# A change to a kernel

A Trainium2 kernel in raw Bass. Each change is traced through the code before it is run; then its result is given, and at the end why.

## The inputs

From the reference program:

~~~python
D_MODEL = 2048
BATCH = 1
SEQ = 512
DEPTH = 1
CONV_WIDTH = D_MODEL // 2
CONV_K = 3
MLSTM_WIDTH = D_MODEL - CONV_WIDTH
MLSTM_HEADS = 4
MLSTM_V = MLSTM_WIDTH // MLSTM_HEADS
MLSTM_QK = MLSTM_V // 2
MLSTM_CHUNK = 64
N_GATE_COLS = 2 * 2 * MLSTM_HEADS
IN_SIZES = [CONV_WIDTH, CONV_WIDTH, CONV_WIDTH,
            MLSTM_HEADS * MLSTM_QK, MLSTM_HEADS * MLSTM_QK,
            MLSTM_WIDTH, MLSTM_WIDTH, N_GATE_COLS]
IN_COLS = sum(IN_SIZES)
PEER_HEADS = 8
N_KEYS = 128
N_EXPERTS = N_KEYS * N_KEYS
PEER_TOPK = 16
PEER_KEY_DIM = 256
PEER_BLOCK = 128
LN_EPS = 1e-5
ALPHA = (2 * DEPTH) ** 0.25
BETA = (8 * DEPTH) ** -0.25
kernel_name = 'hybrid_conv_mlstm_peer_deepnorm_adaln'
_drawn_inputs = setup_inputs
def setup_inputs(seed: int = 0) -> dict:
    key = jax.random.key(seed)
    ks = jax.random.split(key, 20)
    D = D_MODEL
    nrm = lambda k, shape, std: jax.random.normal(k, shape, jnp.float32) * std
    f_bias = jnp.linspace(3.0, 6.0, MLSTM_HEADS)
    gate_offset = jnp.tile(jnp.stack([jnp.zeros(MLSTM_HEADS), f_bias])[None], (2, 1, 1)).reshape(N_GATE_COLS)
    b_in = nrm(ks[5], (DEPTH, IN_COLS), 0.02).at[:, -N_GATE_COLS:].add(gate_offset)
    return {
        'x': nrm(ks[0], (BATCH, SEQ, D), 1.0),
        'c': nrm(ks[1], (BATCH, D), 1.0),
        'w_ada': nrm(ks[2], (DEPTH, D, 6 * D), D ** -0.5),
        'b_ada': nrm(ks[3], (DEPTH, 6 * D), 0.02),
        'w_in': nrm(ks[4], (DEPTH, D, IN_COLS), D ** -0.5),
        'b_in': b_in,
        'conv_w': nrm(ks[6], (DEPTH, CONV_K, CONV_WIDTH), CONV_K ** -0.5),
        'conv_b': nrm(ks[7], (DEPTH, CONV_WIDTH), 0.02),
        'mlstm_norm_w': 1.0 + nrm(ks[8], (DEPTH, MLSTM_WIDTH), 0.02),
        'w_out': nrm(ks[9], (DEPTH, D, D), BETA * D ** -0.5),
        'ln1_w': 1.0 + nrm(ks[10], (DEPTH, D), 0.02),
        'ln1_b': nrm(ks[11], (DEPTH, D), 0.02),
        'peer_wq': nrm(ks[12], (DEPTH, D, PEER_HEADS * PEER_KEY_DIM), D ** -0.5),
        'peer_subkeys': nrm(ks[13], (DEPTH, PEER_HEADS, 2, N_KEYS, PEER_KEY_DIM // 2), (PEER_KEY_DIM // 2) ** -0.5),
        'peer_u': nrm(ks[14], (DEPTH, N_EXPERTS, D), D ** -0.5),
        'peer_v': nrm(ks[15], (DEPTH, N_EXPERTS, D), BETA),
        'ln2_w': 1.0 + nrm(ks[16], (DEPTH, D), 0.02),
        'ln2_b': nrm(ks[17], (DEPTH, D), 0.02),
    }
def setup_inputs(seed=0):
    import zlib
    import numpy as np
    out = dict(_drawn_inputs(seed))
    spreads = {}
    factors = {'conv_b': 3.76, 'mlstm_norm_w': 6.079, 'ln2_w': 2.894, 'ln2_b': 2.826}
    for name, (base, spread) in spreads.items():
        noise = np.random.default_rng([zlib.crc32(name.encode()), seed]).standard_normal(out[name].shape)
        drawn = base * np.exp(spread * noise) if base else spread * noise
        out[name] = __import__('jax').numpy.asarray(drawn.astype(out[name].dtype))
    for name, factor in factors.items():
        out[name] = (out[name] * factor).astype(out[name].dtype)
    return out
~~~

## The kernel

This version passes the check below. Parts that the changes do not touch are left out, as marked.

~~~python
from contextlib import ExitStack
import numpy as np
import concourse.bass as bass
from concourse import mybir
ALU = mybir.AluOpType
ACT = mybir.ActivationFunctionType
F32 = mybir.dt.float32
F32R = mybir.dt.float32r
U32 = mybir.dt.uint32
AX_X = mybir.AxisListType.X
P = 128
T = 512
NT = T // P
D = 2048
KD = D // P
CH = 512
MT = CH // P
SLABS = 4
HEADS, DK, DV = 4, 128, 256
CONV = 1024
GATE_COL = 6144
PH, TOPK, NK = 8, 16, 128
G_TOK = 4
G_SLOTS = 4
NE = NK * NK
ET = NE // P
LN_EPS = 1e-5
LOWEST = float(np.finfo(np.float32).min)
SH1, SC1, G1, SH2, SC2, G2 = (KD * i for i in range(6))
GB_CH, GC_CH, HIN_CH, Q_CH, V_CH, O_CH = 0, 2, 4, 6, 8, 10
J_V, J_CONV, J_O, J_OUT, J_WQ = 2, 4, 10, 12, 16
ADA_FIRST = 8
ADA_ALL = 24
class Tally:
    def __init__(self, eng, sem):
        self.eng, self.sem, self.base, self.k = eng, sem, 0, 0
    def loop(self, i, per):
        self.start, self.per = self.base + self.k, per
        self.base, self.k = i * per + self.start, 0
    def end(self, rounds):
        assert self.k == self.per, (self.k, self.per)
        self.base, self.k = self.start + rounds * self.per, 0
    def mark(self, ins):
        ins.then_inc(self.sem, 1)
        self.k += 1
    def settle(self):
        self.eng.wait_ge(self.sem, self.base + self.k)
    def link(self, ins):
        self.mark(ins)
        self.settle()
def build_layer(nc, x, c, w_ada, b_ada, w_in, b_in, conv_w, conv_b, mlstm_norm_w, w_out, ln1_w, ln1_b,
                peer_wq, peer_subkeys, peer_u, peer_v, ln2_w, ln2_b, out, alpha):
    with ExitStack() as ctx:
        def at(name, shape, offset, dt=F32):
            return nc.alloc_sbuf_tensor_at(name, shape, dt, offset=offset)
        def sem(name):
            return ctx.enter_context(nc.semaphore(name))
        KB = 1024
# ... lines 59 to 67 left out
        def const(name, shape, dt=F32):
            t = at(name, shape, o_const[0], dt)
            n = 4
            for m in shape[1:]:
                n *= m
            o_const[0] += (n + 31) // 32 * 32
            return t
# ... lines 75 to 83 left out
        CONV_W, CONV_B = 32, 56
# ... lines 85 to 94 left out
        H0 = W1 + 33024
# ... lines 96 to 131 left out
        def scratch(name, shape, dt=F32):
            t = at(name, shape, pick[0], dt)
            n = 4
            for m in shape[1:]:
                n *= m
            pick[0] += (n + 31) // 32 * 32
            return t
        ws = scratch("ws", [P, 2, NK])
        ws2 = scratch("ws2", [P, 2, NK])
        top_s = scratch("top_s", [P, 2, TOPK])
        top_i = scratch("top_i", [P, 2, TOPK], U32)
        top_f = scratch("top_f", [P, 2, TOPK])
        cand = scratch("cand", [P, TOPK, TOPK])
        cand2 = scratch("cand2", [P, TOPK, TOPK])
        best_s = scratch("best_s", [P, TOPK])
        best_c = scratch("best_c", [P, TOPK], U32)
        best_j = scratch("best_j", [P, 2, TOPK], U32)
        best_f = scratch("best_f", [P, 2, TOPK])
        hot = scratch("hot", [P, 2, TOPK, TOPK])
        neg_max = scratch("neg_max", [P, PH])
        g_exp = scratch("g_exp", [P, PH, TOPK])
        g_sum = scratch("g_sum", [P, PH])
        g_inv = scratch("g_inv", [P, PH])
        picks = scratch("picks", [P, 3, PH, TOPK])
        G_BATCH = 64
        STEPS_AT = [(5, 10, KD)] * 4 + [(10, KD)] * 2 + [(), ()]
        STEPS = G_BATCH // G_TOK
        assert sum(len(at_k) for at_k in STEPS_AT) == STEPS
        gates_sb = at("gates_sb", [P, NK, G_BATCH], W1)
        hot2 = [at(f"hot2_{i}", [P, G_TOK, NK], H0 + 8 * KB * i, F32R) for i in range(G_SLOTS)]
        hot1 = [at(f"hot1_{i}", [P, G_TOK, 2, NK], H0 + 8 * KB * i + 2 * KB, F32R) for i in range(G_SLOTS)]
        one_hot1 = [at(f"one_hot1_{i}", [P, G_TOK, NK], H0 + 8 * KB * i + 6 * KB) for i in range(G_SLOTS)]
        h_stage = at("h_stage", [P, T], H0 + 32 * KB)
        by_pick = at("by_pick", [P, 3, T + 2 * G_TOK], H0 + 36 * KB)
        a_hi = [at(f"a_hi{i}", [P, 4, T], o_u + 8 * KB * i, F32R) for i in range(2)]
        a_lo = [at(f"a_lo{i}", [P, 4, T], o_u + 16 * KB + 8 * KB * i, F32R) for i in range(2)]
        h_in = [at(f"h_in{i}", [P, 4, T], H0 + 8 * KB * i) for i in range(2)]
        g_in = [at(f"g_in{i}", [P, 4, T], H0 + 16 * KB + 8 * KB * i) for i in range(2)]
        y_acc = at("y_acc", [P, NT, D], W1)
        x1 = at("x1", [P, NT, D], o_u + 32 * KB)
        g2_row = at("g2_row", [P, D], H0 + 34 * KB)
        ln2w_row = at("ln2w_row", [P, D], H0)
        ln2b_row = at("ln2b_row", [P, D], H0 + 16 * KB)
        ps = ctx.enter_context(nc.psum_tensor("ps", [P, 8, CH], F32))
        def batch_slice(q):
            return gates_sb[:, :, q * G_TOK:(q + 1) * G_TOK].rearrange("p a t -> p t a")
        def step_part(s):
            return ps[:, 6:8, :].rearrange("p b (t s a) -> p (b t) s a", s=2, a=NK)[:, :, s, :]
        x1_dram = nc.dram_tensor("x1_scratch", [T, D], F32, kind="Internal").ap()
        h_dram = nc.dram_tensor("h_scratch", [NE, T], F32, kind="Internal").ap()
        g_dram = nc.dram_tensor("g_scratch", [NE, T], F32, kind="Internal").ap()
        x_v = x.rearrange("b (n p) d -> p (b n) d", p=P)
        out_v = out.rearrange("b (n p) d -> p (b n) d", p=P)
        x1_v = x1_dram.rearrange("(n p) d -> p n d", p=P)
        ada_v = w_ada[0].rearrange("(k p) n -> p k n", p=P)
        win_v = w_in[0].rearrange("(k p) n -> p k n", p=P)
        wout_v = w_out[0].rearrange("(k p) n -> p k n", p=P)
        wq_v = peer_wq[0].rearrange("(k p) n -> p k n", p=P)
        pu_v = peer_u[0].rearrange("(e p) (k n) -> p e k n", p=P, n=CH)
        pv_v = peer_v[0].rearrange("(e p) n -> p e n", p=P)
        h_v = h_dram.rearrange("(e p) t -> p e t", p=P)
        g_v = g_dram.rearrange("(e p) t -> p e t", p=P)
        def row(v, lo, n):
            return v[0, lo:lo + n].partition_broadcast(P)
# ... lines 196 to 236 left out
        e_made = sem("e_made")
        p_made = sem("p_made")
        hd_out = sem("hd_out")
        hd_kept = sem("hd_kept")
        conv_done = sem("conv_done")
        yhi_made = sem("yhi_made")
        ylo_made = sem("ylo_made")
        o_added = sem("o_added")
        o_sigd = sem("o_sigd")
        y_gated = sem("y_gated")
        y_turned = sem("y_turned")
        ym_hi = sem("ym_hi")
        ym_lo = sem("ym_lo")
        diag_made = sem("diag_made")
        row_made = sem("row_made")
        row_kept = sem("row_kept")
        x1_made = sem("x1_made")
        x1_out = sem("x1_out")
        sk_turned = sem("sk_turned")
        sk_kept = sem("sk_kept")
        sc_made = sem("sc_made")
        sc_kept = sem("sc_kept")
        u_turned = sem("u_turned")
        eu_hi = sem("eu_hi")
        eu_lo = sem("eu_lo")
        u_done = sem("u_done")
        h_made = sem("h_made")
        h_out = sem("h_out")
        gexp_asked = sem("gexp_asked")
        gexp_made = sem("gexp_made")
        picked = sem("picked")
        pick_turned = sem("pick_turned")
        pick_kept = sem("pick_kept")
        one_hot_made = sem("one_hot_made")
        hot_made = sem("hot_made")
        hot_lo_made = sem("hot_lo_made")
        g_done = sem("g_done")
        g_hi_kept = sem("g_hi_kept")
        g_kept = sem("g_kept")
        g_out = sem("g_out")
        batch_out = sem("batch_out")
        hg_in = [sem(f"hg_in{i}") for i in range(2)]
        a_mul = sem("a_mul")
        ahi_made = sem("ahi_made")
        alo_made = sem("alo_made")
        v_done = sem("v_done")
        v_free = sem("v_free")
        x1_back = sem("x1_back")
        out_made = sem("out_made")
        out_sent = sem("out_sent")
        dve_order = sem("dve_order")
        paced = sem("paced")
        act_order = sem("act_order")
        pool_order = sem("pool_order")
        NC = 20
        NB = ET // 4
        block = ctx.enter_context(nc.Block())
        @block.sync
        def _(sp):
            def load(s, src):
                sp.dma_start(raw[s][:, :, :], src).then_inc(slab_in[s], 16)
# ... lines 298 to 305 left out
            def projection(j, src, col, ada):
                for s in range(SLABS):
                    sp.wait_ge(ada_read, j * 4 + (4 * ADA_FIRST - 4 + s + 1))
                    load(s, src[:, 4 * s:4 * s + 4, bass.ds(col, CH)])
                for s in range(SLABS):
                    sp.wait_ge(lo_made, j * 4 + (s + 1))
                    load(s, ada_v[:, 4 * s:4 * s + 4, bass.ds(ada * CH, CH)])
            with sp.Fori(0, 4, 1) as i:
                projection(i, win_v, (i + Q_CH) * CH, i + ADA_FIRST)
            with sp.Fori(0, 2, 1) as i:
                for r, first in enumerate((HIN_CH, GC_CH, GB_CH)):
                    projection(i * 3 + (J_CONV + r), win_v, (i + first) * CH, i * 3 + (J_CONV + r + ADA_FIRST))
            with sp.Fori(0, 2, 1) as i:
                projection(i + J_O, win_v, (i + O_CH) * CH, i + (J_O + ADA_FIRST))
            with sp.Fori(0, 4, 1) as i:
                projection(i + J_OUT, wout_v, i * CH, i + (J_OUT + ADA_FIRST))
            for s in range(SLABS):
                sp.wait_ge(ada_read, 4 * ADA_ALL - 4 + s + 1)
                load(s, wq_v[:, 4 * s:4 * s + 4, 0:CH])
            with sp.Fori(1, 4, 1) as i:
                for s in range(SLABS):
                    sp.wait_ge(lo_made, i * 4 + (4 * (J_WQ - 1) + s + 1))
                    load(s, wq_v[:, 4 * s:4 * s + 4, bass.ds(i * CH, CH)])
            for s in range(SLABS):
                sp.wait_ge(lo_made, 4 * (NC - 1) + s + 1)
                load(s, pu_v[:, s, :, :])
            with sp.Fori(1, NB, 1) as b:
                for s in range(SLABS):
                    sp.wait_ge(u_turned, b * 8 + (2 * s - 6))
                    load(s, pu_v[:, b * 4 + s, :, :])
            def load_hg(b, i, stored):
                if stored is not None:
                    sp.wait_ge(alo_made, stored)
                sp.dma_start(h_in[i][:, :, :], h_v[:, bass.ds(b * 4, 4), :]).then_inc(hg_in[i], 16)
                sp.dma_start(g_in[i][:, :, :], g_v[:, bass.ds(b * 4, 4), :]).then_inc(hg_in[i], 16)
            sp.wait_ge(h_out, 16 * 96)
            sp.wait_ge(g_out, 32 * T // G_BATCH)
            sp.wait_ge(hot_made, T // G_TOK + 2)
            sp.wait_ge(hot_lo_made, T // G_TOK + 2)
            load_hg(0, 0, None)
            load_hg(1, 1, None)
            for s in range(SLABS):
                sp.wait_ge(u_turned, 2 * (ET - 4 + s + 1))
                load(s, pv_v[:, 0:4, s * CH:s * CH + CH])
            for s in range(SLABS):
                sp.wait_ge(lo_made, 4 * NC + s + 1)
                load(s, pv_v[:, 4:8, s * CH:s * CH + CH])
            with sp.Fori(1, NB // 2, 1) as r:
                for i in range(2):
                    sp.wait_ge(h_out, r * 128 + (64 * i + 64))
                    load_hg(r * 2 + i, i, r * 2 + (i - 1))
                    for s in range(SLABS):
                        sp.wait_ge(lo_made, r * 8 + (4 * i + 4 * NC - 4 + s + 1))
                        load(s, pv_v[:, bass.ds((r * 2 + i) * 4, 4), s * CH:s * CH + CH])
            for n in range(NT):
                sp.wait_ge(out_made, n + 1)
                sp.dma_start(out_v[:, n, :], x1[:, n, :]).then_inc(out_sent, 16)
            sp.wait_ge(out_sent, 16 * NT)
            sp.wait_ge(x1_out, 16 * NT)
        @block.gpsimd
        def _(pool):
            order = Tally(pool, pool_order)
            order.mark(pool.memset(ident[:, :], 0.0))
            order.mark(pool.memset(ones[:, :], 1.0))
            order.mark(pool.memset(sel[:, :, :], 0.0))
            order.mark(pool.memset(gate_b[:, :], 0.0))
            order.settle()
            order.mark(pool.affine_select(out=ident[:, :], in_=ident[:, :], compare_op=ALU.not_equal, fill=1.0,
                                          base=0, pattern=[[-1, P]], channel_multiplier=1))
            order.mark(pool.affine_select(out=mask_fwd[:, :], in_=ones[:, :], compare_op=ALU.is_ge, fill=0.0,
                                          base=0, pattern=[[1, P]], channel_multiplier=-1))
            order.mark(pool.affine_select(out=mask_bwd[:, :], in_=ones[:, :], compare_op=ALU.is_ge, fill=0.0,
                                          base=0, pattern=[[-1, P]], channel_multiplier=1))
            order.mark(pool.affine_select(out=sel[:, :, :], in_=sel[:, :, :], compare_op=ALU.not_equal, fill=1.0,
                                          base=0, pattern=[[-1, HEADS], [0, P]], channel_multiplier=1))
            order.mark(pool.iota(iota[:, :], [[1, P]], base=0, channel_multiplier=0,
                                 allow_small_or_imprecise_dtypes=True))
            order.settle()
            pool.sem_inc(const_made, 1)
            for g in range(4):
                pool.dma_start(gate_b[32 * g:32 * g + HEADS, :],
                               b_in[0, GATE_COL + HEADS * g:GATE_COL + HEADS * (g + 1)].unsqueeze(1)
                               ).then_inc(gate_b_in, 16)
            def ada_add(a, acc):
                pool.wait_ge(ada_read, a * 4 + 4)
                pool.tensor_tensor(acc[:, 0:2, :], acc[:, 0:2, :], acc[:, 2:4, :], ALU.add).then_inc(ada_half, 1)
                pool.wait_ge(ada_half, a + 1)
                pool.tensor_tensor(acc[:, 0, :], acc[:, 0, :], acc[:, 1, :], ALU.add).then_inc(ada_added, 1)
            with pool.Fori(0, ADA_FIRST // 2, 1) as i:
                for k in range(2):
                    ada_add(i * 2 + k, ada_acc[k])
            with pool.Fori(ADA_FIRST, ADA_FIRST + J_CONV, 1) as a:
                ada_add(a, ada_acc[0])
            with pool.Fori(0, 2, 1) as i:
                for r in range(3):
                    ada_add(i * 3 + (ADA_FIRST + J_CONV + r), ada_acc[0])
                for m in range(MT):
                    pool.wait_ge(yhi_made, i * MT + (m + 1))
                    pool.tensor_tensor(yc_lo[:, i * MT + m, :], conv_h[:, m, :],
                                       yc_hi[:, i * MT + m, :].bitcast(F32), ALU.subtract).then_inc(ylo_made, 1)
            with pool.Fori(ADA_FIRST + J_O, ADA_ALL, 1) as a:
                ada_add(a, ada_acc[0])
            def store_h(i):
                pool.wait_ge(h_made, i + 1)
                pool.dma_start(h_v[:, i, :], h_stage[:, :]).then_inc(h_out, 16)
            with pool.Fori(0, 32, 1) as i:
                store_h(i)
            def store_gates(b):
                pool.wait_ge(g_kept, b * STEPS + (STEPS + 1))
                for h in range(2):
                    keys = slice(h * NK // 2, (h + 1) * NK // 2)
                    pool.dma_start(g_dram.rearrange("(a b) t -> b a t", b=P)[:, keys, bass.ds(b * G_BATCH, G_BATCH)],
                                   gates_sb[:, keys, :]).then_inc(g_out, 16)
            def step_rows(b, q):
                i = q % G_SLOTS
                pool.wait_ge(one_hot_made, b * STEPS + (q + 1))
                pool.tensor_tensor(hot1[i][:, :, 1, :], one_hot1[i][:, :, :],
                                   step_lo[:, i, :].unsqueeze(2).to_broadcast([P, G_TOK, NK]), ALU.mult
                                   ).then_inc(hot_lo_made, 1)
            step_rows(0, 0)
            step_rows(0, 1)
            with pool.Fori(0, T // G_BATCH, 1) as b:
                q = 0
                for i in range(8):
                    for _k in STEPS_AT[i]:
                        step_rows(b, q + 2)
                        q += 1
                    store_h(b * 8 + (32 + i))
                    if i == 5:
                        store_gates(b)
                pool.wait_ge(g_out, b * 32 + 32)
                pool.sem_inc(batch_out, 1)
            pool.wait_ge(g_out, 32 * T // G_BATCH)
            pool.memset(y_acc[:, :, :], 0.0).then_inc(y_zero, 1)
            with pool.Fori(96, ET, 1) as i:
                store_h(i)
        @block.scalar
        def _(act):
            order = Tally(act, act_order)
            act.dma_start(c_rows[:, :], c.rearrange("b (k p) -> (b k) p", p=P)).then_inc(small_in, 16)
            act.dma_start(ada_rows[:, :], b_ada[0].rearrange("(k p) -> k p", p=P)).then_inc(small_in, 16)
            act.dma_start(vec_rows[0:32, :], b_in[0, 0:32 * P].rearrange("(k p) -> k p", p=P)).then_inc(small_in, 16)
            act.dma_start(vec_rows[32:56, :], conv_w[0].rearrange("w (k p) -> (w k) p", p=P)).then_inc(small_in, 16)
            act.dma_start(vec_rows[56:64, :], conv_b[0].rearrange("(k p) -> k p", p=P)).then_inc(small_in, 16)
            act.wait_ge(small_in, 80)
            act.activation(c_sig[:, :], c_rows[:, :], ACT.Sigmoid).then_inc(silu_made, 1)
            def root(n, width):
                act.wait_ge(sqrt_asked, n)
                act.activation(rstd[:, 0:width], rstd[:, 0:width], ACT.Sqrt).then_inc(sqrt_made, 1)
            def split_u(r, scale, shift):
                act.wait_ge(mod_ready, r + 1)
                with act.Fori(0, KD // 4, 1) as i:
                    order.loop(i, 2)
                    for k in range(4):
                        if k % 2:
                            act.wait_ge(x_turned, i * 4 + (KD * r + k + 1))
                            act.wait_ge(ulo_made, i * 4 + (KD * r + k + 1))
                            order.link(act.activation(u_f[k][:, :], ps[:, 4 + k, :], ACT.Identity,
                                                      scale=mod[:, bass.ds(i * 4 + (scale + k), 1)],
                                                      bias=mod[:, bass.ds(i * 4 + (shift + k), 1)]))
                        else:
                            act.wait_ge(uf_made, i * 2 + (KD // 2 * r + k // 2 + 1))
                        act.activation(u_hi[:, i * 4 + k, :], u_f[k][:, :], ACT.Copy).then_inc(uhi_made, 1)
                    order.end(KD // 4)
            def hi(s, loaded, used, count):
                act.wait_ge(slab_in[s], loaded)
                act.wait_ge(used, count)
                act.activation(w_hi[s % 2][:, :, :], raw[s][:, :, :], ACT.Copy).then_inc(hi_made, 1)
            def chunk(j, loaded, loaded_next):
                hi(1, loaded, tile_done, 1 + j * 4)
                hi(2, loaded, slab_used, j * 3 + 1)
                hi(3, loaded, slab_used, j * 3 + 2)
                if loaded_next is not None:
                    hi(0, loaded_next, slab_used, j * 3 + 3)
            def paired(j):
                chunk(j, j * 32 + 16 * (ADA_FIRST + 1), j * 32 + 16 * (ADA_FIRST + 3))
# ... lines 482 to 525 left out
            for k in range(8):
                act.wait_ge(y_turned, k + 1)
                act.activation(u_hi[:, k, :], ps[:, 4 + k % 4, :], ACT.Copy).then_inc(ym_hi, 1)
            act.dma_start(ln1w_row[:, :], row(ln1_w, 0, D)).then_inc(rows_in, 16)
            act.dma_start(ln1b_row[:, :], row(ln1_b, 0, D)).then_inc(rows_in, 16)
            for n in range(NT):
                act.dma_start(xz[:, n, :], x_v[:, n, :]).then_inc(x_in, 16)
            with act.Fori(0, 3, 1) as i:
                paired(i + J_OUT)
            first_wq = 16 * (ADA_FIRST + 2 * J_WQ + 1)
            chunk(J_WQ - 1, first_wq - 32, first_wq)
            act.wait_ge(tile_done, 1 + 4 * J_WQ)
            act.dma_start(sk_raw[:, :, :], peer_subkeys[0].rearrange("h s n k -> n (h s) k")).then_inc(small_in, 16)
            root(3, NT)
            for n in range(NT):
                act.wait_ge(x1_made, n + 1)
                act.dma_start(x1_v[:, n, :], xz[:, n, :]).then_inc(x1_out, 16)
            root(4, NT)
            split_u(1, SC2, SH2)
            with act.Fori(0, 3, 1) as i:
                chunk(i + J_WQ, i * 16 + first_wq, i * 16 + (first_wq + 16))
            chunk(NC - 1, first_wq + 48, None)
            def turn_hi(i, par):
                for h in range(2):
                    act.wait_ge(u_turned, i * 2 + (h + 1))
                    act.activation(w_hi[par][:, 2 * h:2 * h + 2, :], ps[:, 2 * h:2 * h + 2, :], ACT.Copy
                                   ).then_inc(eu_hi, 1)
            def gelu(i, par):
                act.wait_ge(u_done, i + 1)
                act.activation(h_stage[:, :], ps[:, 4 + par, :], ACT.Gelu).then_inc(h_made, 1)
            def stored(i):
                act.wait_ge(h_out, i * 16 + 16)
            act.wait_ge(tile_done, 1 + 4 * NC)
            turn_hi(0, 0)
            turn_hi(1, 1)
            act.sem_inc(gexp_made, 1)
            with act.Fori(0, NT, 1) as r:
                for h in range(PH):
                    gelu(r * 8 + h, h % 2)
                    act.wait_ge(gexp_asked, r * 8 + (h + 1))
                    act.activation(g_exp[:, h, :], best_s[:, :], ACT.Exp, bias=neg_max[:, h:h + 1],
                                   accum_out=g_sum[:, h:h + 1]).then_inc(gexp_made, 1)
                    turn_hi(r * 8 + (h + 2), h % 2)
                    stored(r * 8 + h)
            def keep_gates(b, q):
                act.wait_ge(g_done, b * STEPS + (q + 1 + G_SLOTS))
                if q == 0:
                    act.wait_ge(batch_out, b + 1)
                act.activation(batch_slice(q), step_part(0), ACT.Copy).then_inc(g_hi_kept, 1)
            with act.Fori(0, T // G_BATCH, 1) as b:
                q = 0
                for n in range(8):
                    for k in STEPS_AT[n]:
                        if k < KD:
                            keep_gates(b, q)
                            q += 1
                    gelu(b * 8 + (32 + n), n % 2)
                    if KD in STEPS_AT[n]:
                        keep_gates(b, q)
                        q += 1
                    turn_hi(b * 8 + (34 + n), n % 2)
                    stored(b * 8 + (32 + n))
            with act.Fori(0, 15, 1) as r:
                for n in range(2):
                    gelu(r * 2 + (96 + n), n)
                    turn_hi(r * 2 + (98 + n), n)
                    stored(r * 2 + (96 + n))
            gelu(ET - 2, 0)
            stored(ET - 2)
            def v_hi(s, loaded, done):
                act.wait_ge(slab_in[s], loaded)
                if done is not None:
                    act.wait_ge(v_done, 1 + done)
                act.activation(w_hi[s % 2][:, :, :], raw[s][:, :, :], ACT.Copy).then_inc(hi_made, 1)
            def a_split(b, par, done):
                act.wait_ge(a_mul, b + 1)
                if done is not None:
                    act.wait_ge(v_done, 1 + done)
                act.activation(a_hi[par][:, :, :], h_in[par][:, :, :], ACT.Copy).then_inc(ahi_made, 1)
            def v_block(b, par, last):
                for dc in range(SLABS):
                    if dc < 3:
                        v_hi(dc + 1, b * 16 + 16 * 77, b * 16 + 4 * dc)
                    elif not last:
                        v_hi(0, b * 16 + 16 * 78, b * 16 + 12)
                    if dc == 1 and not last:
                        a_split(b + 1, 1 - par, b * 16)
            v_hi(0, 16 * 77, None)
            act.wait_ge(u_done, ET)
            a_split(0, 0, None)
            gelu(ET - 1, 1)
            act.dma_start(x1[:, :, :], x1_v).then_inc(x1_back, 16)
            with act.Fori(0, NB // 2 - 1, 1) as r:
                v_block(r * 2, 0, False)
                v_block(r * 2 + 1, 1, False)
            v_block(NB - 2, 0, False)
# ... lines 622 to 627 left out
        def _(dve):
# ... lines 629 to 635 left out
            def root(n, width):
                order.settle()
                dve.tensor_scalar(rstd[:, 0:width], mv[:, 0:width, 1], LN_EPS, None, ALU.add).then_inc(sqrt_asked, 1)
                dve.wait_ge(sqrt_made, n)
                order.link(dve.reciprocal(rstd[:, 0:width], rstd[:, 0:width]))
            def row_stats(n):
                for q in range(4):
                    order.mark(dve.bn_stats(stat[:, n, q, :], xz[:, n, q * CH:(q + 1) * CH]))
                order.settle()
                order.mark(dve.bn_aggr(mv[:, n, :], stat[:, n, :, :]))
            def normal(n):
                return dve.tensor_scalar(xz[:, n, :], xz[:, n, :], mv[:, n, 0:1], rstd[:, n:n + 1],
                                         ALU.subtract, ALU.mult)
            def affine(z, w_row, b_row, made):
                for n in range(NT):
                    order.mark(dve.scalar_tensor_tensor(z[:, n, :], z[:, n, :], mv[:, n, 0:1], w_row[:, :],
                                                        ALU.subtract, ALU.mult))
                    order.settle()
                    dve.scalar_tensor_tensor(z[:, n, :], z[:, n, :], rstd[:, n:n + 1], b_row[:, :],
                                             ALU.mult, ALU.add).then_inc(made, 1)
# ... lines 656 to 668 left out
            def lo(s, n):
                dve.wait_ge(hi_made, n)
                dve.tensor_tensor(w_lo[s % 2][:, :, :], raw[s][:, :, :], w_hi[s % 2][:, :, :].bitcast(F32),
                                  ALU.subtract).then_inc(lo_made, 1)
# ... lines 673 to 687 left out
            def ada_keep(a):
                dve.wait_ge(ada_reduced, a + 1)
                dve.tensor_tensor(mod[:, bass.ds(a * 4, 4)], ps[:, 6, 0:4], b_ada_c[:, bass.ds(a * 4, 4)],
                                  ALU.add).then_inc(ada_kept, 1)
            def chunk(j, read_bank, prepare=None):
                for s in range(1, SLABS):
                    lo(s, j * 4 + (s + 1))
                ada_chunk(j + ADA_FIRST, j * 32 + 16 * (ADA_FIRST + 2), ada_acc[0], j + ADA_FIRST)
                if prepare:
                    prepare()
                lo(0, j * 4 + 5)
                for m in range(MT):
                    dve.wait_ge(tile_done, 1 + j * 4 + (m + 1))
                    read_bank(m)
                ada_keep(j + ADA_FIRST)
# ... lines 703 to 759 left out
                def keep_qk(m):
                    dve.tensor_scalar(qk[:, i, m, :], ps[:, m, :], vec_c[:, bass.ds(i * MT + (Q_CH * MT + m), 1)],
                                      None, ALU.add).then_inc(bank_free, 1)
# ... lines 763 to 770 left out
                def keep_v(t):
                    dve.tensor_tensor(v_aug[:, t, bass.ds(i * 2, 2), 0:DV],
                                      ps[:, t, :].rearrange("p (h v) -> p h v", h=2),
                                      v_bias[:, bass.ds(i * CH, CH)].rearrange("p (h v) -> p h v", h=2),
                                      ALU.add).then_inc(bank_free, 1)
                chunk(i + J_V, keep_v)
            dve.wait_ge(bank_free, 4 * J_CONV + 4)
            def live(d, st):
                return slice(st * P, T) if d == 0 else slice(0, (st + 1) * P)
            def exponents(n):
                h, d = n // 2, n % 2
                dve.wait_ge(m_made, h + 1)
                if n >= 2:
                    dve.wait_ge(hd_out, NT * (n - 1))
                for st in range(NT):
                    dve.tensor_scalar(prob[d][:, st, live(d, st)], ps[:, 4 + d, live(d, st)],
                                      a_col[:, d, st, h:h + 1], 0.0, ALU.subtract, ALU.max).then_inc(e_asked, 1)
# ... lines 788 to 841 left out
                def col(first, m):
                    return vec_c[:, bass.ds(i * MT + (first + m), 1)]
                def keep_h(m):
                    dve.wait_ge(ylo_made, i * MT + MT)
                    dve.tensor_scalar(conv_h[:, m, :], ps[:, m, :], col(HIN_CH * MT, m), None, ALU.add
                                      ).then_inc(bank_free, 1)
                def keep_c(m):
                    dve.scalar_tensor_tensor(conv_c[:, m, 1:T + 1], ps[:, m, :], col(GC_CH * MT, m),
                                             conv_h[:, m, :], ALU.add, ALU.mult).then_inc(bank_free, 1)
# ... lines 851 to 861 left out
                def keep_y(m):
                    dve.scalar_tensor_tensor(conv_h[:, m, :], ps[:, m, :], col(GB_CH * MT, m), conv_h[:, m, :],
                                             ALU.add, ALU.mult).then_inc(conv_done, 1)
# ... lines 865 to 877 left out
                def head(t, h):
                    return (h_sum[:, t, bass.ds(i * 2 + h, 1), :].rearrange("p h v -> p (h v)"),
                            bass.ds(i * 2 + (4 * t + h), 1))
                def centre():
                    for t in range(NT):
                        for h in range(2):
                            hs, q = head(t, h)
                            order.mark(dve.scalar_tensor_tensor(hs, hs, mv[:, q, 0:1].rearrange("p a b -> p (a b)"),
                                                                norm_row[:, bass.ds(i * 2 * DV + h * DV, DV)],
                                                                ALU.subtract, ALU.mult))
                def keep_o(t):
                    dve.tensor_tensor(o_sig[:, t, :], ps[:, t, :], o_bias[:, bass.ds(i * CH, CH)], ALU.add
                                      ).then_inc(o_added, 1)
# ... lines 891 to 905 left out
            def spread_diag(col, tiles, q):
                w = len(tiles)
                for m in range(w):
                    order.mark(dve.tensor_scalar(tiles[m], ident[:, :], mod[:, bass.ds(q * w + (col + m), 1)], None,
                                                 ALU.mult))
                order.settle()
                dve.sem_inc(diag_made, 1)
            def spread_keep(dst, w, q, made):
                dve.wait_ge(row_made, made)
                dve.tensor_copy(dst[:, bass.ds(q * (w * P), w * P)], ps[:, 7, 0:w * P]).then_inc(row_kept, 1)
# ... lines 916 to 922 left out
                def keep_z(t):
                    order.link(dve.tensor_tensor(ps[:, t, :], ps[:, t, :], g1_row[:, bass.ds(i * CH, CH)], ALU.mult))
                    z = xz[:, t, bass.ds(i * CH, CH)]
                    dve.scalar_tensor_tensor(z, z, alpha, ps[:, t, :], ALU.mult, ALU.add).then_inc(bank_free, 1)
# ... lines 927 to 956 left out
            def q_chunk(i, last):
                for s in range(1, SLABS):
                    lo(s, i * 4 + (4 * J_WQ + s + 1))
                if not last:
                    lo(0, i * 4 + (4 * J_WQ + 5))
                for m in range(MT):
                    dve.wait_ge(tile_done, 1 + i * 4 + (4 * J_WQ + m + 1))
                    dve.tensor_copy(q_t[:, i * MT + m, :], ps[:, m, :]).then_inc(bank_free, 1)
# ... lines 965 to 967 left out
            with dve.Fori(0, NT, 1) as t:
                for g in range(4):
                    dve.wait_ge(sc_made, t * 4 + (g + 1))
                    dve.tensor_copy(scores[:, t, 4 * g:4 * g + 4, :], ps[:, 4 + g, :].rearrange("p (a b) -> p a b", a=4)
                                    ).then_inc(sc_kept, 1)
            def turn_lo(i, par):
                for h in range(2):
                    dve.wait_ge(eu_hi, i * 2 + (h + 1))
                    dve.tensor_tensor(w_lo[par][:, 2 * h:2 * h + 2, :], ps[:, 2 * h:2 * h + 2, :],
                                      w_hi[par][:, 2 * h:2 * h + 2, :].bitcast(F32), ALU.subtract).then_inc(eu_lo, 1)
            def pick(t, h, meanwhile=None):
                dve.wait_ge(gexp_made, t * 8 + (h + 1))
                order.link(dve.tensor_copy(ws[:, :, :], scores[:, t, 2 * h:2 * h + 2, :]))
                dve.sem_inc(paced, 1)
                for half, src in ((0, ws), (8, ws2)):
                    for s in range(2):
                        order.mark(dve.max(top_s[:, s, half:half + 8], src[:, s, :]))
                    order.settle()
                    dve.sem_inc(paced, 1)
                    for s in range(2):
                        order.mark(dve.max_index(top_i[:, s, half:half + 8], top_s[:, s, half:half + 8], src[:, s, :]))
                    if half == 0:
                        for s in range(2):
                            order.mark(dve.match_replace(ws2[:, s, :], top_s[:, s, 0:8], ws[:, s, :], LOWEST))
# ... lines 992 to 1024 left out
            def step_rows(b, q):
                tok = bass.ds(b * G_BATCH + q * G_TOK, G_TOK)
                i = q % G_SLOTS
                shape = [P, G_TOK, NK]
                keys = iota[:, :].unsqueeze(1).to_broadcast(shape)
                dve.wait_ge(g_done, b * STEPS + (q + 1))
                order.mark(dve.tensor_copy(step_hi[:, i, :], by_pick[:, 2, tok]))
                order.mark(dve.tensor_tensor(one_hot1[i][:, :, :], by_pick[:, 0, tok].unsqueeze(2).to_broadcast(shape),
                                             keys, ALU.is_equal))
                order.settle()
                dve.tensor_tensor(step_lo[:, i, :], by_pick[:, 2, tok], step_hi[:, i, :].bitcast(F32),
                                  ALU.subtract).then_inc(one_hot_made, 1)
                order.mark(dve.tensor_tensor(hot2[i][:, :, :], by_pick[:, 1, tok].unsqueeze(2).to_broadcast(shape),
                                             keys, ALU.is_equal))
                dve.tensor_tensor(hot1[i][:, :, 0, :], one_hot1[i][:, :, :],
                                  step_hi[:, i, :].bitcast(F32).unsqueeze(2).to_broadcast(shape), ALU.mult
                                  ).then_inc(hot_made, 1)
            def keep_gates(b, q):
                dve.wait_ge(g_hi_kept, b * STEPS + (q + 1))
                dve.tensor_tensor(batch_slice(q), batch_slice(q), step_part(1), ALU.add).then_inc(g_kept, 1)
            turn_lo(0, 0)
            def keep_picks(r):
                dve.wait_ge(pick_turned, r + 1)
                order.link(dve.tensor_copy(by_pick[:, :, bass.ds(r * P, P)],
                                           ps[:, 6, 0:3 * P].rearrange("p (c t) -> p c t", c=3)))
                dve.sem_inc(pick_kept, 1)
            def pick_tile(r, meanwhile=None):
                for h in range(PH):
                    turn_lo(r * 8 + (h + 1), (h + 1) % 2)
                    pick(r, h, meanwhile if h == 0 else None)
                dve.wait_ge(gexp_made, r * 8 + (PH + 1))
                order.link(dve.reciprocal(g_inv[:, :], g_sum[:, :]))
                order.mark(dve.tensor_tensor(picks[:, 2, :, :], g_exp[:, :, :],
                                             g_inv[:, :].unsqueeze(2).to_broadcast([P, PH, TOPK]), ALU.mult))
                order.settle()
                dve.sem_inc(picked, 1)
            pick_tile(0)
            with dve.Fori(0, NT - 1, 1) as r:
                order.loop(r, PH * 27 + 3)
                pick_tile(r + 1, lambda: keep_picks(r))
                order.end(NT - 1)
            keep_picks(NT - 1)
            order.link(dve.memset(by_pick[:, :, T:T + 2 * G_TOK], 0.0))
            step_rows(0, 0)
            step_rows(0, 1)
            with dve.Fori(0, T // G_BATCH, 1) as b:
                order.loop(b, 3 * STEPS)
                q = 0
                for n in range(8):
                    turn_lo(b * 8 + (33 + n), (n + 1) % 2)
                    for _k in STEPS_AT[n]:
                        step_rows(b, q + 2)
                        keep_gates(b, q)
                        q += 1
                order.end(T // G_BATCH)
            dve.wait_ge(g_done, G_SLOTS + T // G_TOK)
            def spread_g2(q):
                spread_diag(G2, [mask_fwd[:, :], mask_bwd[:, :]], q)
            with dve.Fori(0, 7, 1) as r:
                order.loop(r, 2)
                for n in range(4):
                    turn_lo(r * 4 + (97 + n), (n + 1) % 2)
                    if n == 0:
                        spread_g2(r)
                    if n == 1:
                        spread_keep(g2_row, 2, r, r + 5)
                order.end(7)
            turn_lo(ET - 3, 1)
            spread_g2(7)
            turn_lo(ET - 2, 0)
            spread_keep(g2_row, 2, 7, 12)
            turn_lo(ET - 1, 1)
            def gated(b, par):
                dve.wait_ge(hg_in[par], (b >> 1) * 32 + 32 if isinstance(b, int) else b * 16 + 32 - 16 * par)
                dve.tensor_tensor(h_in[par][:, :, :], h_in[par][:, :, :], g_in[par][:, :, :], ALU.mult
                                  ).then_inc(a_mul, 1)
            def gated_lo(b, par):
                dve.wait_ge(ahi_made, b + 1)
                dve.tensor_tensor(a_lo[par][:, :, :], h_in[par][:, :, :], a_hi[par][:, :, :].bitcast(F32),
                                  ALU.subtract).then_inc(alo_made, 1)
            def v_block(b, par, last):
                for dc in range(SLABS):
                    if dc < 3 or not last:
                        lo((dc + 1) % 4, b * 4 + (4 * NC + dc + 2))
                    if dc == 0 and not last:
                        gated(b + 1, 1 - par)
                    if dc == 1 and not last:
                        gated_lo(b + 1, 1 - par)
                    for t in range(NT):
                        dve.wait_ge(v_done, 1 + b * 16 + (4 * dc + t + 1))
                        y = y_acc[:, t, dc * CH:(dc + 1) * CH]
                        dve.tensor_tensor(y, y, ps[:, (4 * dc + t) % 8, :], ALU.add).then_inc(v_free, 1)
            gated(0, 0)
# ... lines 1118 to 1151 left out
        def _(pe):
# ... lines 1153 to 1155 left out
            def ada_reduce(a, acc=ada_acc[0]):
                pe.wait_ge(ada_added, a + 1)
                pe.wait_ge(ada_kept, 1 + a)
                for m in range(4):
                    mm = pe.matmul(ps[:, 6, m:m + 1], acc[:, 0, m * P:(m + 1) * P], ones[:, 0:1],
                                   start=True, stop=True)
                mm.then_inc(ada_reduced, 1)
# ... lines 1163 to 1174 left out
            def three(bank, stat_hi, stat_lo, mov_hi, mov_lo, first, last):
                pe.matmul(bank, stat_hi, mov_hi, start=first, stop=False)
                pe.matmul(bank, stat_hi, mov_lo, start=False, stop=False)
                return pe.matmul(bank, stat_lo, mov_hi, start=False, stop=last)
            def u_tile(k):
                return u_hi[:, k, :], u_lo[:, k, :]
            def y_tile(k):
                if k < 8:
                    return yc_hi[:, k, :], yc_lo[:, k, :]
                return u_hi[:, k - 8, :], u_lo[:, k - 8, :]
# ... lines 1185 to 1236 left out
            def head_inputs(h):
                if h:
                    pe.wait_ge(e_asked, 2 * NT * h)
                for d in range(2):
                    mm = pe.matmul(ps[:, 4 + d, :], sel[:, h, :], g_M[:, d, :], start=True, stop=True)
                mm.then_inc(m_made, 1)
                if h:
                    pe.wait_ge(p_made, 2 * NT * h)
                for st in range(NT):
                    pe.matmul(ps[:, st, :], qk[:, 1, h, st * P:(st + 1) * P], qk[:, 0, h, :], start=True, stop=True
                              ).then_inc(s_made, 1)
# ... lines 1248 to 1281 left out
            def spread(tiles, made):
                pe.wait_ge(diag_made, made)
                pe.wait_ge(row_kept, made)
                for m in range(len(tiles)):
                    mm = pe.matmul(ps[:, 7, m * P:(m + 1) * P], ones[:, :], tiles[m], start=True, stop=True)
                mm.then_inc(row_made, 1)
# ... lines 1288 to 1315 left out
            def turn_u(i, slot, loaded, read):
                pe.wait_ge(slab_in[slot], loaded)
                for h in range(2):
                    if read is not None:
                        pe.wait_ge(eu_lo, read + h)
                    for k in range(8 * h, 8 * h + 8):
                        own = slice((k % 4) * P, (k % 4 + 1) * P)
                        mm = pe.transpose(ps[:, k // 4, own], raw[slot][:, k // 4, own], ident[:, :])
                    mm.then_inc(u_turned, 1)
            def u_products(i, par, between={}):
                pe.wait_ge(eu_lo, i * 2 + 2)
                for k in range(KD):
                    if k in between:
                        between[k]()
                    own = slice((k % 4) * P, (k % 4 + 1) * P)
                    mm = three(ps[:, 4 + par, :], w_hi[par][:, k // 4, own], w_lo[par][:, k // 4, own], *u_tile(k),
                               k == 0, k == KD - 1)
                mm.then_inc(u_done, 1)
            def u_step(i, n, loaded, between={}):
                turn_u(i + 1, (n + 1) % 4, loaded, i * 2 + 1)
                u_products(i, n % 2, between)
                if KD in between:
                    between[KD]()
            def step_products(b, q):
                pe.wait_ge(hot_made, b * STEPS + (q + 1))
                pe.wait_ge(hot_lo_made, b * STEPS + (q + 1))
                pe.wait_ge(g_kept, b * STEPS + (q + 1))
                for t in range(G_TOK):
                    mm = pe.matmul(ps[:, 6 + t // 2, (t % 2) * 2 * NK:(t % 2 + 1) * 2 * NK],
                                   hot2[q % G_SLOTS][:, t, :],
                                   hot1[q % G_SLOTS][:, t, :, :].rearrange("p s a -> p (s a)"), start=True, stop=True)
                mm.then_inc(g_done, 1)
            turn_u(0, 0, 16 * 45, None)
            def turn_picks(r):
                pe.wait_ge(picked, r + 1)
                pe.wait_ge(pick_kept, 1 + r)
                for c in range(3):
                    mm = pe.transpose(ps[:, 6, c * P:(c + 1) * P], picks[:, c, :, :].rearrange("p h k -> p (h k)"),
                                      ident[:, :])
                mm.then_inc(pick_turned, 1)
# ... lines 1356 to 1369 left out
            def spread_g2(made):
                spread([mask_fwd[:, :], mask_bwd[:, :]], made)
# ... lines 1372 to 1375 left out
            for n in range(3):
                u_step(124 + n, n, 16 * 76, {KD // 2: lambda: spread_g2(12)} if n == 1 else {})
            u_products(ET - 1, 1)
            def v_block(b, par):
                pe.wait_ge(alo_made, b + 1)
                for dc in range(SLABS):
                    pe.wait_ge(lo_made, b * 4 + (4 * NC + dc + 1))
                    for t in range(NT):
                        pe.wait_ge(v_free, b * 16 + (4 * dc + t + 1))
                        own = slice(t * P, (t + 1) * P)
                        for e in range(4):
                            mm = three(ps[:, (4 * dc + t) % 8, :], a_hi[par][:, e, own], a_lo[par][:, e, own],
                                       w_hi[dc % 2][:, e, :], w_lo[dc % 2][:, e, :], e == 0, e == 3)
                        mm.then_inc(v_done, 1)
            pe.wait_ge(h_made, ET)
            with pe.Fori(0, NB // 2, 1) as r:
                for i in range(2):
                    v_block(r * 2 + i, i)
_INS = ['x', 'c', 'w_ada', 'b_ada', 'w_in', 'b_in', 'conv_w', 'conv_b', 'mlstm_norm_w', 'w_out', 'ln1_w', 'ln1_b',
        'peer_wq', 'peer_subkeys', 'peer_u', 'peer_v', 'ln2_w', 'ln2_b']
_OUT = (1, T, D)
def kernel(**inputs):
# ... lines 1398 to 1401 left out
    for name in _INS:
        a = np.ascontiguousarray(inputs[name])
        arrays[f"in_{name}_dram"] = a
        args.append(nc.dram_tensor(f"in_{name}_dram", a.shape, mybir.dt.from_np(a.dtype), kind="ExternalInput").ap())
    args.append(nc.dram_tensor("out_dram", _OUT, F32, kind="ExternalOutput").ap())
# ... lines 1407 to 1410 left out
~~~

## The check

Each version is built for the chip and then run in the instruction-level simulator with its race detector on. The run must end, and the outputs must be finite and agree with the reference within bounds. A version can fail by a data race, a semaphore race, a deadlock, NaN or inf, wrong values, a read of memory that it has not written, or a refusal by the build. The simulator fills memory that was never written with NaN and refuses most reads of bytes that still belong to an earlier tile.

## Change 1, to the kernel above

~~~diff
--- before.py
+++ after.py
@@ -161,7 +161,7 @@
         hot2 = [at(f"hot2_{i}", [P, G_TOK, NK], H0 + 8 * KB * i, F32R) for i in range(G_SLOTS)]
         hot1 = [at(f"hot1_{i}", [P, G_TOK, 2, NK], H0 + 8 * KB * i + 2 * KB, F32R) for i in range(G_SLOTS)]
         one_hot1 = [at(f"one_hot1_{i}", [P, G_TOK, NK], H0 + 8 * KB * i + 6 * KB) for i in range(G_SLOTS)]
-        h_stage = at("h_stage", [P, T], H0 + 32 * KB)
+        h_stage = [at(f"h_stage{i}", [P, T], H0 + (32 + 2 * i) * KB) for i in range(2)]
         by_pick = at("by_pick", [P, 3, T + 2 * G_TOK], H0 + 36 * KB)
         a_hi = [at(f"a_hi{i}", [P, 4, T], o_u + 8 * KB * i, F32R) for i in range(2)]
         a_lo = [at(f"a_lo{i}", [P, 4, T], o_u + 16 * KB + 8 * KB * i, F32R) for i in range(2)]
@@ -261,7 +261,7 @@
         eu_lo = sem("eu_lo")
         u_done = sem("u_done")
         h_made = sem("h_made")
-        h_out = sem("h_out")
+        h_out = [sem(f"h_out{i}") for i in range(2)]
         gexp_asked = sem("gexp_asked")
         gexp_made = sem("gexp_made")
         picked = sem("picked")
@@ -338,7 +338,8 @@
                     sp.wait_ge(alo_made, stored)
                 sp.dma_start(h_in[i][:, :, :], h_v[:, bass.ds(b * 4, 4), :]).then_inc(hg_in[i], 16)
                 sp.dma_start(g_in[i][:, :, :], g_v[:, bass.ds(b * 4, 4), :]).then_inc(hg_in[i], 16)
-            sp.wait_ge(h_out, 16 * 96)
+            for par in range(2):
+                sp.wait_ge(h_out[par], 16 * 48)
             sp.wait_ge(g_out, 32 * T // G_BATCH)
             sp.wait_ge(hot_made, T // G_TOK + 2)
             sp.wait_ge(hot_lo_made, T // G_TOK + 2)
@@ -352,7 +353,8 @@
                 load(s, pv_v[:, 4:8, s * CH:s * CH + CH])
             with sp.Fori(1, NB // 2, 1) as r:
                 for i in range(2):
-                    sp.wait_ge(h_out, r * 128 + (64 * i + 64))
+                    for par in range(2):
+                        sp.wait_ge(h_out[par], r * 64 + (32 * i + 32))
                     load_hg(r * 2 + i, i, r * 2 + (i - 1))
                     for s in range(SLABS):
                         sp.wait_ge(lo_made, r * 8 + (4 * i + 4 * NC - 4 + s + 1))
@@ -405,11 +407,12 @@
                                        yc_hi[:, i * MT + m, :].bitcast(F32), ALU.subtract).then_inc(ylo_made, 1)
             with pool.Fori(ADA_FIRST + J_O, ADA_ALL, 1) as a:
                 ada_add(a, ada_acc[0])
-            def store_h(i):
+            def store_h(i, par, stage=0):
                 pool.wait_ge(h_made, i + 1)
-                pool.dma_start(h_v[:, i, :], h_stage[:, :]).then_inc(h_out, 16)
-            with pool.Fori(0, 32, 1) as i:
-                store_h(i)
+                pool.dma_start(h_v[:, i, :], h_stage[stage][:, :]).then_inc(h_out[par], 16)
+            with pool.Fori(0, 16, 1) as i:
+                for par in range(2):
+                    store_h(i * 2 + par, par)
             def store_gates(b):
                 pool.wait_ge(g_kept, b * STEPS + (STEPS + 1))
                 for h in range(2):
@@ -430,15 +433,16 @@
                     for _k in STEPS_AT[i]:
                         step_rows(b, q + 2)
                         q += 1
-                    store_h(b * 8 + (32 + i))
+                    store_h(b * 8 + (32 + i), i % 2, i % 2)
                     if i == 5:
                         store_gates(b)
                 pool.wait_ge(g_out, b * 32 + 32)
                 pool.sem_inc(batch_out, 1)
             pool.wait_ge(g_out, 32 * T // G_BATCH)
             pool.memset(y_acc[:, :, :], 0.0).then_inc(y_zero, 1)
-            with pool.Fori(96, ET, 1) as i:
-                store_h(i)
+            with pool.Fori(0, 16, 1) as i:
+                for par in range(2):
+                    store_h(i * 2 + (96 + par), par)
         @block.scalar
         def _(act):
             order = Tally(act, act_order)
@@ -550,11 +554,11 @@
                     act.wait_ge(u_turned, i * 2 + (h + 1))
                     act.activation(w_hi[par][:, 2 * h:2 * h + 2, :], ps[:, 2 * h:2 * h + 2, :], ACT.Copy
                                    ).then_inc(eu_hi, 1)
-            def gelu(i, par):
+            def gelu(i, par, stage=0):
                 act.wait_ge(u_done, i + 1)
-                act.activation(h_stage[:, :], ps[:, 4 + par, :], ACT.Gelu).then_inc(h_made, 1)
-            def stored(i):
-                act.wait_ge(h_out, i * 16 + 16)
+                act.activation(h_stage[stage][:, :], ps[:, 4 + par, :], ACT.Gelu).then_inc(h_made, 1)
+            def stored(half, par):
+                act.wait_ge(h_out[par], half * 16 + 16)
             act.wait_ge(tile_done, 1 + 4 * NC)
             turn_hi(0, 0)
             turn_hi(1, 1)
@@ -566,7 +570,7 @@
                     act.activation(g_exp[:, h, :], best_s[:, :], ACT.Exp, bias=neg_max[:, h:h + 1],
                                    accum_out=g_sum[:, h:h + 1]).then_inc(gexp_made, 1)
                     turn_hi(r * 8 + (h + 2), h % 2)
-                    stored(r * 8 + h)
+                    stored(r * 4 + h // 2, h % 2)
             def keep_gates(b, q):
                 act.wait_ge(g_done, b * STEPS + (q + 1 + G_SLOTS))
                 if q == 0:
@@ -579,19 +583,19 @@
                         if k < KD:
                             keep_gates(b, q)
                             q += 1
-                    gelu(b * 8 + (32 + n), n % 2)
+                    gelu(b * 8 + (32 + n), n % 2, n % 2)
                     if KD in STEPS_AT[n]:
                         keep_gates(b, q)
                         q += 1
                     turn_hi(b * 8 + (34 + n), n % 2)
-                    stored(b * 8 + (32 + n))
+                    stored(b * 4 + (31 + n) // 2, (31 + n) % 2)
             with act.Fori(0, 15, 1) as r:
                 for n in range(2):
                     gelu(r * 2 + (96 + n), n)
                     turn_hi(r * 2 + (98 + n), n)
-                    stored(r * 2 + (96 + n))
+                    stored(r + 48, n)
             gelu(ET - 2, 0)
-            stored(ET - 2)
+            stored(ET // 2 - 1, 0)
             def v_hi(s, loaded, done):
                 act.wait_ge(slab_in[s], loaded)
                 if done is not None:
@@ -1087,6 +1091,7 @@
                     if n == 0:
                         spread_g2(r)
                     if n == 1:
+                        dve.wait_ge(h_out[1], 16 * 48)
                         spread_keep(g2_row, 2, r, r + 5)
                 order.end(7)
             turn_lo(ET - 3, 1)
~~~

### Trace

**Step 1. Hunks in order.**
- `h_stage` becomes two [P, T] fp32 tiles, at `H0+32K` and `H0+34K`, 2 KiB each.
- `h_out` becomes two semaphores, one per parity of the expert tile.
- SP: the wait for 96 stores becomes 48 on each parity, and the wait in the `Fori(1, NB // 2)` loop becomes `r * 64 + (32 * i + 32)` on each.
- Pool: `store_h` takes `par` and `stage`. The first and last loops are unrolled by two with stage 0, and the middle loop uses stage `i % 2`.
- ACT: `gelu` takes `stage`, and `stored` takes `half, par`. In the middle loop `stored` names the previous tile.
- DVE: `wait_ge(h_out[1], 16 * 48)` is added before each `spread_keep(g2_row, ...)` of the seven-trip loop.

**Step 2. Bytes of the second stage.** `h_stage1` covers H0+34K to H0+36K. `by_pick` starts at 36K, `g_in[1]` ends at 32K and slot 3 of `hot2`/`hot1`/`one_hot1` ends at 32K. `g2_row` covers 34K to 42K, so it overlaps `h_stage1`. The earlier tenants in the left-out allocation lines cannot be judged. Every store of stage 1 follows a gelu that wrote it: `pool.wait_ge(h_made, i + 1)` closes an unwritten read.

**Step 3. First loop.** r=0, h=0: gelu(0) writes stage 0, Pool stores it and raises `h_out[0]` to 16, and ACT waits `0*16+16`. h=1: `h_out[1]` reaches 16, and the wait is for 16. r=3, h=7 gives half 15, par 1, target 256, which is 16 odd stores up to tile 31. Each store ends before the next gelu, so counts and reuse agree.

**Step 4. Middle loop, reuse of a stage.** b=0, n=0: gelu(32) writes stage 0, and `stored(15, 1)` is store 31, already complete. n=1: gelu(33) writes stage 1, and `stored(16, 0)` waits for 272, store 32. n=2: gelu(34) reuses stage 0 after that wait. b=3, n=0: gelu(56) writes stage 0, and `stored(27, 1)` waits for 448, which is 28 odd stores, through tile 55. b=7, n=7: gelu(95) writes stage 1, and `stored(47, 0)` waits for 768, store 94. Stage contents are never overwritten under a live store here. Store i+2 uses the semaphore of store i, and store i is waited for after gelu(i+1), so each semaphore has one store in flight inside this loop.

**Step 5. Did removing the wait on the current tile lose an order?** The old `stored` came after `turn_hi(i+2)`, so it did not protect bank `4+par` from `u_products(i+2)`. That product depends on `eu_lo`, on `eu_hi`, and on ACT's FIFO order behind gelu(i), all unchanged. Pool needs only `h_made`. No engine gained a wait on something issued later, so no cycle arises here.

**Step 6. Last loop.** gelu(96) writes stage 0, whose last store, 94, was waited for. `stored(48, 0)` waits for 784, store 96. gelu(97) then writes stage 0 and `stored(48, 1)` waits for 784, store 97. The end: gelu(126), `stored(63, 0)` waits for 1024, 64 even stores, then gelu(127) writes stage 0. The bytes are safe.

**Step 7. Who waits for store 95?** After gelu(95) ACT waits for store 94. After gelu(96) it waits on `h_out[0]` for store 96. Then gelu(97) raises `h_made` to 98 and Pool issues store 97 on `h_out[1]`. No printed wait of ACT or Pool on `h_out[1]` stands between stores 95 and 97: Pool waits on `g_out` for gate stores alone, then memsets `y_acc`. So stores 95 and 97 can both be outstanding on `h_out[1]`, unless something else orders them.

**Step 8. Does another engine order them?** Tile 97 needs `turn_lo(97)`, which is n=0 of the DVE loop. The new DVE wait is at n=1, after `turn_lo(98)`, so gelu(97) does not depend on it. PE's `u_products(97)` needs `eu_lo` of 196, also given before that wait. SP's waits on `h_out` precede the H and G loads, which do not feed tile 97. None of these closes the gap.

**Step 9. Does the DMA queue order them?** Both are [128, 512] stores from Pool, on all 16 engines. The Trainium skill's DMA page says the increment is a strongly ordered write, after earlier writes of that engine. All 16 increments of store 96 precede gelu(97), which argues that on silicon store 95 has landed by then. The same page also says that two in-flight DMAs sharing a semaphore can meet the first one's threshold with the second's increments, and that the ordering an author has is the completion semaphore. A detector that orders DMAs by semaphore waits alone sees no wait between 95 and 97.

**Step 10. Which waits suffer?** `dve.wait_ge(h_out[1], 16 * 48)` and SP's `16 * 48` need stores 1, 3, ..., 95. With 47 complete the value is 752. Fifteen increments of 95 and one of 97 make 768 too. The DVE wait would then not prove that store 95 has read `h_stage1`, and `g2_row` is written over it. If the wait is taken as proof of 95, the overlap is closed at r=0 and in all later trips. The wait cannot hang, since store 95 does not depend on DVE past `turn_lo(98)`.

**Step 11. SP's counts.** Block 2r+i reads tiles up to 8r+4i+3, so each parity needs 4r+2i+2 stores, times 16, which is `r * 64 + (32 * i + 32)`. For r=1, i=0 that is 96, six stores, tiles 0 to 11. From tile 97 on each store is waited for before the next gelu, so later thresholds are unambiguous.

**Step 12. Legality.** One more semaphore is small beside the 256 on the core, of which some are reserved. ACT writes fp32 to SBUF, and Pool DMAs from SBUF to DRAM without a cast. Nothing for the build to refuse is visible.

**Step 13. Weighing.** Stage reuse and all totals hold. The one open place is the seam between the middle and last loops, where store 95 is skipped by ACT's waits and store 97 shares its semaphore. If only semaphore waits order DMAs, the waits for 768 on `h_out[1]` are ambiguous, and a semaphore race should be reported, ahead of a data race on `g2_row`. If stores on one queue are taken as completing in order, the version should pass, the riskiest access being `g2_row` over `h_stage1`, closed by the DVE wait. The forecast leans to the semaphore race, with real doubt.

Verdict before the run: it fails with a semaphore race (chance of passing: 42 in 100).

### Result

The version passed the check.

## Why change 1 passed

A near version failed with a semaphore race:

~~~text
SemaphoreRace: Activation (I-2236) waits for semaphore $171 h_out >= 528, which can be met by Pool (I-1134) (incremented it to 528) and also by Pool (I-1154) (incremented it to 544): on hardware the wait may pass after either.
~~~

From that version to this one (the hunks that bear on the fault; 4 others are left out):

~~~diff
--- before.py
+++ after.py
@@ -262,5 +262,5 @@
         u_done = sem("u_done")
         h_made = sem("h_made")
-        h_out = sem("h_out")
+        h_out = [sem(f"h_out{i}") for i in range(2)]
         gexp_asked = sem("gexp_asked")
         gexp_made = sem("gexp_made")
@@ -406,9 +408,10 @@
             with pool.Fori(ADA_FIRST + J_O, ADA_ALL, 1) as a:
                 ada_add(a, ada_acc[0])
-            def store_h(i, stage=0):
+            def store_h(i, par, stage=0):
                 pool.wait_ge(h_made, i + 1)
-                pool.dma_start(h_v[:, i, :], h_stage[stage][:, :]).then_inc(h_out, 16)
-            with pool.Fori(0, 32, 1) as i:
-                store_h(i)
+                pool.dma_start(h_v[:, i, :], h_stage[stage][:, :]).then_inc(h_out[par], 16)
+            with pool.Fori(0, 16, 1) as i:
+                for par in range(2):
+                    store_h(i * 2 + par, par)
             def store_gates(b):
                 pool.wait_ge(g_kept, b * STEPS + (STEPS + 1))
@@ -431,5 +434,5 @@
                         step_rows(b, q + 2)
                         q += 1
-                    store_h(b * 8 + (32 + i), i % 2)
+                    store_h(b * 8 + (32 + i), i % 2, i % 2)
                     if i == 5:
                         store_gates(b)
@@ -554,6 +558,6 @@
                 act.wait_ge(u_done, i + 1)
                 act.activation(h_stage[stage][:, :], ps[:, 4 + par, :], ACT.Gelu).then_inc(h_made, 1)
-            def stored(i):
-                act.wait_ge(h_out, i * 16 + 16)
+            def stored(half, par):
+                act.wait_ge(h_out[par], half * 16 + 16)
             act.wait_ge(tile_done, 1 + 4 * NC)
             turn_hi(0, 0)
@@ -585,12 +589,12 @@
                         q += 1
                     turn_hi(b * 8 + (34 + n), n % 2)
-                    stored(b * 8 + (31 + n))
+                    stored(b * 4 + (31 + n) // 2, (31 + n) % 2)
             with act.Fori(0, 15, 1) as r:
                 for n in range(2):
                     gelu(r * 2 + (96 + n), n)
                     turn_hi(r * 2 + (98 + n), n)
-                    stored(r * 2 + (96 + n))
+                    stored(r + 48, n)
             gelu(ET - 2, 0)
-            stored(ET - 2)
+            stored(ET // 2 - 1, 0)
             def v_hi(s, loaded, done):
                 act.wait_ge(slab_in[s], loaded)
@@ -1088,5 +1092,5 @@
                         spread_g2(r)
                     if n == 1:
-                        dve.wait_ge(h_out, 16 * 96)
+                        dve.wait_ge(h_out[1], 16 * 48)
                         spread_keep(g2_row, 2, r, r + 5)
                 order.end(7)
~~~

The danger is a wait that two stores in flight can both feed. The near run shows it. Its `stored(b * 8 + (31 + n))` at n=1 waits for 528, store 32, after gelu(33) has already let Pool issue store 33 on the same `h_out`. The message names these two totals, 528 and 544.

Here `.then_inc(h_out[par], 16)` puts neighbouring stores on different semaphores. In the middle loop, `stored(b * 4 + (31 + n) // 2, (31 + n) % 2)` waits for store i-1 before gelu(i+1), so store i+1 meets no unfinished store on its semaphore.

The weakest place is the seam. No wait for store 95 stands between it and store 97, both on `h_out[1]`. ACT's `stored(r + 48, n)` at r=0, n=0 does wait for 784 on `h_out[0]`, the full count of store 96, before gelu(97). The Trainium skill's DMA page says each engine's increment is strongly ordered after that engine's earlier writes, and that all 16 engines post one on the Pool path. Store 96's full count therefore implies store 95's. Within one ring a later packet's write also comes after an earlier packet's read, though not after an earlier write, so store 95's read of `h_stage1` is over by then too; the pass is consistent with this but does not print its reason.

`dve.wait_ge(h_out[1], 16 * 48)` then protects `h_stage1` from `g2_row`.

On a chip. No chip run of this version is shown, and a pass in the simulator leaves that open.

The trace in hindsight. Steps 10 and 13 went wrong. Step 10 supposed "Fifteen increments of 95 and one of 97 make 768 too". But store 97 needs gelu(97), which follows `stored(r + 48, n)` for store 96 on ACT. Step 9 had already set down that all 16 increments of store 96 come first and that each is strongly ordered on its engine. With that, no increment of 95 can be missing when store 97 is issued, so the mixture cannot occur.

Step 13 set this aside for an assumed detector that "orders DMAs by semaphore waits alone", which nothing printed supports. The skill page's warning about two DMAs sharing a semaphore concerns two in flight with no full count of a DMA between them on the same engines. The near version's stores 32 and 33 are that case; stores 95 and 97 are not. The recounted thresholds in steps 3, 4, 6 and 11 hold.

To carry over. When stores are double-buffered with the wait moved one tile back, check each pair that shares a semaphore, the loop seams above all. For Pool stores that use all 16 engines, a waited full count of a store issued between the two also settles the earlier one, through the strongly ordered increments; the ring alone orders only a later packet's write after an earlier packet's read.
